# A change to a kernel

A Trainium2 kernel in raw Bass for eight cores. Each change is traced through the code before it is run; then its result is given, and at the end why.

## The inputs

From the reference program:

~~~python
D_MODEL = 1024
BATCH = 1
SEQ = 1024
DEPTH = 1
N_HEADS = 16
HEAD_DIM = 64
MIX_WIDTH = N_HEADS * HEAD_DIM
N_MIXERS = 2
SB_Q_BLOCK = 128
MOBA_BLOCK = 256
MOBA_TOPK = 3
MOBA_Q_CHUNK = 32
REL_BUCKETS = 32
REL_MAX_DIST = 128
LN_EPS = 1e-5
DEEPNORM_ALPHA = (2.0 * DEPTH) ** 0.25
DEEPNORM_BETA = (8.0 * DEPTH) ** -0.25
NEG_INF = -1e30
kernel_name = "hybrid_stickbreak_moba_deepnorm"
_drawn_inputs = setup_inputs
def setup_inputs(seed: int = 0) -> dict:
    key = jax.random.key(seed)
    kx, kin, kout, kg, kb, kr = jax.random.split(key, 6)
    x = jax.random.normal(kx, (BATCH, SEQ, D_MODEL), jnp.float32)
    w_in = jax.random.normal(kin, (DEPTH, D_MODEL, 4 * MIX_WIDTH), jnp.float32) * D_MODEL ** -0.5
    w_out = (jax.random.normal(kout, (DEPTH, MIX_WIDTH, D_MODEL), jnp.float32)
             * MIX_WIDTH ** -0.5 * DEEPNORM_BETA)
    ln_g = 1.0 + 0.02 * jax.random.normal(kg, (DEPTH, D_MODEL), jnp.float32)
    ln_b = 0.02 * jax.random.normal(kb, (DEPTH, D_MODEL), jnp.float32)
    rel_table = 0.2 * jax.random.normal(kr, (REL_BUCKETS, N_HEADS), jnp.float32)
    return {"x": x, "w_in": w_in, "w_out": w_out, "ln_g": ln_g, "ln_b": ln_b,
            "rel_table": rel_table}
def setup_inputs(seed=0):
    import zlib
    import numpy as np
    out = dict(_drawn_inputs(seed))
    spreads = {}
    factors = {}
    for name, (base, spread) in spreads.items():
        noise = np.random.default_rng([zlib.crc32(name.encode()), seed]).standard_normal(out[name].shape)
        drawn = base * np.exp(spread * noise) if base else spread * noise
        out[name] = __import__('jax').numpy.asarray(drawn.astype(out[name].dtype))
    for name, factor in factors.items():
        out[name] = (out[name] * factor).astype(out[name].dtype)
    return out
~~~

## The kernel

This version passes the check below. Parts that the changes do not touch are left out, as marked.

~~~python
from contextlib import ExitStack
import concourse.bass as bass
from concourse import mybir
F32 = mybir.dt.float32
F32R = mybir.dt.float32r
BF16 = mybir.dt.bfloat16
ALU = mybir.AluOpType
ACT = mybir.ActivationFunctionType
CORES = 8
P = 128
SEQ = 1024
DM = 1024
HEAD = 64
PAIRS = DM // (2 * HEAD)
KT = DM // P
ROWS = SEQ // CORES
LATE = ROWS // 2
HALF = SEQ // 2
QH = HALF // P
SCALE = float(HEAD) ** -0.5
ALPHA = 2.0 ** 0.25
EPS = 1e-5
QG_, K_, V_, WO_, RES_ = range(5)
FIRST = 2
V_PAIRS = 4
GROUPS = PAIRS // V_PAIRS
V_COLS = V_PAIRS * P
W_COLS = (slice(0, 2 * DM), slice(2 * DM, 3 * DM), slice(3 * DM, 3 * DM + KT * V_COLS))
W_SIZE = W_COLS[V_].stop
UNITS = tuple(tuple(slice(a, a + DM) for a in range(whole.start, whole.stop, DM)) for whole in W_COLS)
PIECE_STARTS = (0, 2, 4)
PIECES = tuple(slice(a * P, b * P) for a, b in zip(PIECE_STARTS, (*PIECE_STARTS[1:], KT)))
PIECE_AFTER = {1: 1, 3: 2}
FIRST_ORDER = ((0, 0), (1, 0), (0, 1), (1, 1), (0, 2), (1, 2), (0, 3), (1, 3), (0, 4), (0, 5), (1, 4), (0, 6), (1, 5),
               (0, 7), (1, 6), (1, 7))
HALVES = (0, 1)
SAME_WEIGHTS = (0, 2, 1)
PROJ = (0, 1)
ZB = (2, 3)
GB = 4
TB = (5, 6)
OB = 7
YB = PROJ
X_BUFS = 4
WARM_UP = 36
CHUNKS = 3
K_AFTER_TILES = {2: (0, 6), 5: (1, 2), 6: (1, 6)}
TILES_AFTER_K = {(0, 2): 0, (1, 0): 4, (1, 4): 5}
FIRST_TILES = 2
RAWS = 2
EARLY_RAWS = 3
SILUS = 3
OUT_ORDER = tuple(range(PAIRS))
STORES = (slice(0, HALF), slice(HALF, 3 * DM // 4), slice(3 * DM // 4, DM))
def schedule():
    def split(n, part):
        return [("split_w", n, (part, u)) for u in range(len(UNITS[part]))]
    def turn(p, *chunks):
        return [(step, p, i) for i in chunks for step in ("turn_w", "turn_read")]
    def tile(g, kt):
        return [("v", g, kt), ("v_read", g, kt)]
    first_v = split(0, V_)
    steps = [("first", 0, 0), *first_v[:3], ("k_read", 0, 0), ("k_read", 0, 1), first_v[3], ("own", 0, 0),
             *split(0, QG_), *split(2, K_)]
    steps += [("v_both", 0, 0), ("v_read", 0, 0), ("v_read", 0, 1), ("qg", 0, 0), ("qg", 0, 1), *split(1, QG_), ("v", 0, 2), ("turn_qg", 0, 0),
              ("v_read", 0, 2), *tile(0, 3), ("z", 0, 0), ("z", 0, 1), ("v", 0, 4), ("k_read", 1, 0),
              ("v_read", 0, 4), ("z", 0, 2), ("k_read", 1, 1), ("qg", 1, 0), ("qg", 1, 1), *turn(0, 0), ("v", 0, 5),
              *split(2, QG_), ("v_read", 0, 5), *turn(0, 1), ("turn_qg", 1, 0), *turn(0, 2), *tile(0, 6), ("z", 1, 0), ("z", 1, 1), *tile(0, 7), ("z", 1, 2)]
    steps += [("k", 2, (0, 0)), ("qg", 2, 0), ("qg", 2, 1), *split(3, QG_), *values(0), ("gate", 0, 0),
              ("k", 2, (0, 1)), ("k_read", 2, 0), ("turn_qg", 2, 0), *turn(1, 0), ("k", 2, (1, 0)), *turn(1, 1, 2),
              ("split_w", 1, (V_, 0)), ("k", 2, (1, 1)), ("k_read", 2, 1), *values(1), ("gate", 1, 0), *split(3, K_),
              ("z", 2, 0)]
    for p in range(3, V_PAIRS + 1):
        o = p - 1
        steps += [("qg", p, 0), ("z", o, 1), ("qg", p, 1), ("z", o, 2), *split(p + 1, QG_), ("k", p, (0, 0)),
                  *[("split_w", 1, (V_, 2))] * (p == 4), ("k", p, (0, 1)), ("k_read", p, 0), *turn(o, 0), ("turn_qg", p, 0), ("k", p, (1, 0)), *turn(o, 1, 2),
                  ("split_w", 1, (V_, 1 if p == 3 else 3)), ("k", p, (1, 1)), ("k_read", p, 1), *values(o),
                  ("gate", o, 0), *split(p + 1, K_), ("z", p, 0)]
    steps += [("v", 1, 0), ("z", 4, 1), ("z", 4, 2), ("v_read", 1, 0), *tile(1, 1), ("qg", 5, 0), ("qg", 5, 1),
              *split(6, QG_), *tile(1, 2), *turn(4, 0, 1), *tile(1, 3), *turn(4, 2), ("turn_qg", 5, 0), ("k", 5, (0, 0)),
              ("k", 5, (0, 1)), ("k_read", 5, 0), ("k", 5, (1, 0)), ("k", 5, (1, 1)), ("k_read", 5, 1), *split(6, K_),
              *tile(1, 4), ("z", 5, 0), *tile(1, 5), ("z", 5, 1), ("z", 5, 2), ("qg", 6, 0), ("qg", 6, 1),
              *split(7, QG_), *tile(1, 6), ("turn_qg", 6, 0), *tile(1, 7)]
    steps += [("k", 6, (0, 0)), ("split_wo", 0, 0), *values(4), ("gate", 4, 0), ("k", 6, (0, 1)), ("k_read", 6, 0),
              *turn(5, 0), ("split_wo", 1, 0), ("k", 6, (1, 0)), *turn(5, 1, 2), ("split_wo", 2, 0), ("k", 6, (1, 1)),
              ("k_read", 6, 1), *values(5), ("gate", 5, 0), *split(7, K_), ("z", 6, 0)]
    steps += [("qg", 7, 0), ("z", 6, 1), ("qg", 7, 1), ("z", 6, 2), ("split_wo", 3, 0), ("k", 7, (0, 0)),
              ("k", 7, (0, 1)), ("k_read", 7, 0), *turn(6, 0), ("turn_qg", 7, 0), ("split_wo", 4, 0), ("k", 7, (1, 0)),
              *turn(6, 1, 2), ("z", 7, 0), ("k", 7, (1, 1)), ("split_wo", 5, 0), ("k_read", 7, 1), ("res", 0, 0)]
    steps += [("values", 6, 0), ("values", 6, 1), ("out", 0, 0), ("out", 1, 0), ("z", 7, 1), ("z", 7, 2), ("o_read", 6, 0),
              ("o_read", 6, 1), ("gate", 6, 0), ("out", 0, 1), ("out", 1, 1), ("out", 2, 0), ("out", 2, 1), *turn(7, 0, 1),
              ("out", 3, 0), ("out", 3, 1), *turn(7, 2), ("split_wo", 6, 0), ("out", 4, 0), ("out", 4, 1),
              ("split_wo", 7, 0), *values(7), ("gate", 7, 0), ("out", 5, 0), ("out", 5, 1), ("residual", 0, 0),
              ("out", 6, 0), ("out", 6, 1), ("out", 7, 0), ("out", 7, 1)]
    return steps
def values(p):
    return [("values", p, 0), ("values", p, 1), ("o_read", p, 0), ("o_read", p, 1)]
STEPS = schedule()
RING = [(K_, 0, 0), (V_, 0, 0)] + [
    {"split_wo": (WO_, n, 0), "res": (RES_, 0, 0), "split_w": (i and i[0], n, i and i[1])}[step] for step, n, i in STEPS
    if step in ("split_wo", "res") or step == "split_w" and n]
RING_AT = {item: at for at, item in enumerate(RING)}
EARLY_RING = RING_AT[WO_, 0, 0]
RING_SLOT = [at % (EARLY_RAWS if at < EARLY_RING else RAWS) for at in range(len(RING))]
RING_BEFORE = [max((n for n in range(at) if RING_SLOT[n] == RING_SLOT[at]), default=None) for at in range(len(RING))]
RING_LOADS = [sum(RING_SLOT[n] == RING_SLOT[at] for n in range(1, at + 1)) for at in range(len(RING))]
LAST_THIRD = max(at for at in range(len(RING)) if RING_SLOT[at] == RAWS)
def stick_breaking_rows(nc, xT, xT_own, x_own, w_qg, w_k, w_v, w_out, ln_g, ln_b, identity, first_key, out):
    with ExitStack() as ctx:
        starts = {}
        def sb(name, shape, dt=F32):
            starts[name] = -(-nc.sbuf_base // 32) * 32
            return ctx.enter_context(nc.sbuf_tensor(name, shape, dt))
        def over(name, home, column, shape):
            return nc.alloc_sbuf_tensor_at(name, shape, F32, offset=starts[home] + 4 * column)
        def sem(name):
            return ctx.enter_context(nc.semaphore(name))
        ps = ctx.enter_context(nc.psum_tensor("ps", [P, 8, HALF], F32))
# ... lines 119 to 123 left out
        w_hi = sb("w_hi", [P, W_SIZE], F32R)
        w_lo = sb("w_lo", [P, W_SIZE], F32R)
        k_hi = sb("k_hi", [P, HALF], F32R)
        k_lo = sb("k_lo", [P, HALF], F32R)
        k_both = sb("k_both", [P, 2, HALF], F32R)
        q_diag = sb("q_diag", [P, 2, P], F32R)
        q_own = sb("q_own", [P, 2, 2, P], F32R)
        qg = sb("qg", [P, 2 * P])
        g_sig = sb("g_sig", [P, ROWS])
        silu = sb("silu", [P, SILUS, ROWS])
        vv = sb("vv", [P, KT, 2 * V_PAIRS, 2 * HEAD], F32R)
        keep = sb("keep", [P, CHUNKS, 1 + HALF])
# ... lines 136 to 142 left out
        ident = sb("ident", [P, P])
# ... lines 144 to 163 left out
        early_loaded = {key: sem(f"early_loaded_{('qg', 'k', 'v')[key[0]]}{key[1]}") for key in early_raw}
# ... lines 165 to 169 left out
        w_hi_done = [sem(f"w_hi_done_{n}") for n in ("qg", "k", "v")]
        w_split = [sem(f"w_split_{n}") for n in ("qg", "k", "v")]
# ... lines 172 to 174 left out
        v_done = sem("v_done")
        qg_done = sem("qg_done")
        qg_copied = sem("qg_copied")
        qg_turned = sem("qg_turned")
        q_hi_done = sem("q_hi_done")
        qg_split = sem("qg_split")
        k_hi_done = sem("k_hi_done")
        k_split = sem("k_split")
        v_hi_done = sem("v_hi_done")
        v_split = sem("v_split")
# ... lines 185 to 189 left out
        turned = sem("turned")
# ... lines 191 to 196 left out
        gated_parts = sem("gated_parts")
# ... lines 198 to 207 left out
        stored = sem("stored")
        def k_parts(p, h):
            return CHUNKS * p + (1, CHUNKS)[h]
        def hi_count(part, n, u):
            return len(UNITS[part]) * n + u + 1 if part != K_ else n + 1 + FIRST * (len(PIECES) - 1)
        def wait_split(engine, part, n, u):
            if part == WO_:
                engine.wait_ge(wo_split, WO_ORDER.index(n) + 1)
            elif part == RES_:
                engine.wait_ge(res_split, 1)
            elif part == K_ and n < FIRST:
                engine.wait_ge(piece_split, FIRST * (len(PIECES) - 1) + n + 1)
            else:
                engine.wait_ge(w_split[part], n - FIRST + 1 if part == K_ else len(UNITS[part]) * n + u + 1)
        def wo_parts(e):
            if e == 7:
                return [halves(t[:, 0, :]) for t in (x_hi, x_lo)]
            cols = (*UNITS[V_], *UNITS[QG_], *UNITS[K_])[e]
            return [halves(t[:, cols]) for t in (w_hi, w_lo)]
        def raw_of(part, n, u):
            if n == 0 and (part, u) in early_raw:
                return early_raw[part, u]
            slot = RING_SLOT[RING_AT[part, n, u]]
            return w_raw[:, slot, :] if slot < RAWS else third_raw[:, :]
        def halves(ap):
            return ap.rearrange("p (h c) -> p h c", h=2)
        def raw_sem(part, n, u):
            if n == 0 and (part, u) in early_raw:
                return early_loaded[part, u]
            return raw_loaded[RING_SLOT[RING_AT[part, n, u]]]
        def wait_raw(engine, part, n, u):
            if n == 0 and (part, u) in early_raw:
                engine.wait_ge(early_loaded[part, u], 16)
            else:
                at = RING_AT[part, n, u]
                engine.wait_ge(raw_loaded[RING_SLOT[at]], 16 * RING_LOADS[at])
        def v_bank(g, kt):
            return (PROJ if g or kt >= FIRST_TILES else ZB)[kt % 2]
        def turned_parts(i):
            tile, slot = ((wt0, 0), (wt1, 0), (wt1, 2))[i]
            return tile[:, :, slot, :], tile[:, :, slot + 1, :]
        def turn_bank(p, i):
            return TB[(CHUNKS * p + i) % 2]
        def value_tiles(j):
            return vv[:, j, :, 0:HEAD], vv[:, j, :, HEAD:2 * HEAD]
        def o_cols(head):
            return slice(2 * ROWS * head, 2 * ROWS * (head + 1))
        def mine(head):
            return slice(head * HEAD, (head + 1) * HEAD)
        def gated_hi(p):
            return gated_pair[:, p, 0, :]
        def gated_lo(p):
            return gated_pair[:, p, 1, :]
# ... lines 261 to 280 left out
            def load_piece(p, n):
                raw = k1_raw if p else raw_of(K_, 0, 0)
                sp.dma_start(raw[:, PIECES[n]], w_k[p, :, PIECES[n]]).then_inc(piece_loaded[p][n], 16)
# ... lines 284 to 325 left out
        def _(pe):
            def project_k(w_tiles, h, k, product, bank, last_product):
                w = w_tiles[product % 2][:, k * P:(k + 1) * P]
                x = (x_hi, x_hi, x_lo)[product][:, k, h * HALF:(h + 1) * HALF]
                last = k == KT - 1 and product == last_product
                mm = nc.tensor.matmul(ps[:, bank, :], w, x, start=(k == 0 and product == 0), stop=last)
                if last:
                    mm.then_inc(k_done, 1)
# ... lines 334 to 346 left out
            def keys(p, h, piece):
                if piece == 0:
                    wait_split(pe, K_, p, 0)
                    if p in K_AFTER_TILES:
                        g, kt = K_AFTER_TILES[p]
                        pe.wait_ge(v_split, KT * g + kt + h + 1)
                    else:
                        pe.wait_ge(k_split, k_parts(p - 1, h))
                for k in range(piece * KT // 2, (piece + 1) * KT // 2):
                    for product in SAME_WEIGHTS:
                        project_k((w_hi[:, W_COLS[K_]], w_lo[:, W_COLS[K_]]), h, k, product, PROJ[h], SAME_WEIGHTS[-1])
            def project_v(g, kt):
                if (g, kt - kt % 2) in TILES_AFTER_K:
                    pe.wait_ge(k_split, k_parts(TILES_AFTER_K[g, kt - kt % 2], kt % 2))
                else:
                    pe.wait_ge(v_split, KT * g + kt - 1)
                for k in range(KT):
                    if kt == 0 and k % 2 == 0:
                        wait_split(pe, V_, g, k // 2)
                    start = W_COLS[V_].start + k * V_COLS
                    for product in range(3):
                        x = (x_hi, x_hi, x_lo)[product][:, k, kt * P:(kt + 1) * P]
                        w = (w_hi, w_lo, w_hi)[product][:, start:start + V_COLS]
                        mm = nc.tensor.matmul(ps[:, PROJ[kt % 2], :], x, w, start=(k == 0 and product == 0),
                                              stop=(k == KT - 1 and product == 2))
                mm.then_inc(v_done, 1)
            def project_first_v():
                for k in range(KT):
                    if k % 2 == 0:
                        wait_split(pe, V_, 0, k // 2)
                    start = W_COLS[V_].start + k * V_COLS
                    for kt in range(FIRST_TILES):
                        for product in range(3):
                            x = (x_hi, x_hi, x_lo)[product][:, k, kt * P:(kt + 1) * P]
                            w = (w_hi, w_lo, w_hi)[product][:, start:start + V_COLS]
                            last = k == KT - 1 and product == 2
                            mm = nc.tensor.matmul(ps[:, ZB[kt], :], x, w, start=(k == 0 and product == 0), stop=last)
                            if last:
                                mm.then_inc(v_done, 1)
            def project_qg(p, piece):
                if piece == 0:
                    if p == 0:
                        pe.wait_ge(x_lo_done, KT + 2)
                    else:
                        pe.wait_ge(qg_copied, p)
                        pe.wait_ge(qg_split, p)
                wait_split(pe, QG_, p, piece)
                for k in range(piece * KT // 2, (piece + 1) * KT // 2):
                    for product in range(3):
                        x = (own_hi, own_hi, own_lo)[product][:, k, :]
                        w = (w_hi, w_lo, w_hi)[product][:, 2 * k * P:2 * (k + 1) * P]
                        last = k == KT - 1 and product == 2
                        mm = nc.tensor.matmul(ps[:, GB, 0:2 * P], x, w, start=(k == 0 and product == 0), stop=last)
                if piece == 1:
                    mm.then_inc(qg_done, 1)
            def turn_qg(p):
                if p == 0:
                    pe.wait_ge(consts_loaded, 32)
                else:
                    pe.wait_ge(qg_split, p)
                pe.wait_ge(qg_copied, p + 1)
                for i in range(2):
                    mm = nc.tensor.transpose(ps[:, GB, (2 + i) * P:(3 + i) * P], qg[:, i * P:(i + 1) * P], ident[:, :])
                mm.then_inc(qg_turned, 1)
            def scores(p, c):
                n = CHUNKS * p + c
                if c == 0:
                    pe.wait_ge(qg_split, p + 1)
                pe.wait_ge(k_split, n + 1)
                if n >= len(ZB):
                    pe.wait_ge(sigmoids_done, n - len(ZB) + 1)
                else:
                    pe.wait_ge(v_split, n + 1)
                products = 3 if c == 0 else 2
                for product in range(products):
                    if c == 0:
                        q = q_diag[:, (0, 0, 1)[product], :]
                        k = (k_hi, k_lo, k_hi)[product][:, :]
                    else:
                        q = q_own[:, c - 1, product, :]
                        k = k_both[:, c - 1, :]
                    mm = nc.tensor.matmul(ps[:, ZB[n % 2], :], q, k, start=(product == 0),
                                          stop=(product == products - 1))
                mm.then_inc(z_done, 1)
            def turn(p, i):
                n = CHUNKS * p + i
                pe.wait_ge(w_ready, n + 1)
                if n >= 2:
                    pe.wait_ge(turned_split, n - 1)
                else:
                    pe.wait_ge(k_split, k_parts(1, n))
                for t in range(QH):
                    mm = nc.tensor.transpose(ps[:, turn_bank(p, i), t * P:(t + 1) * P], take[:, i, t * P:(t + 1) * P],
                                             ident[:, :])
                mm.then_inc(turned, 1)
            def values(p, head):
                pe.wait_ge(turned_split, CHUNKS * p + 2 + head)
                if head == 0:
                    pe.wait_ge(v_split, KT * (p // V_PAIRS + 1))
                    if p:
                        pe.wait_ge(o_summed, 2 * p)
                cols = o_cols(head)
                whole = ps[:, OB, cols].rearrange("p (b s q) -> p b s q", b=2, s=2)
                for n, kt in enumerate([*range(QH, KT), *range(QH)]):
                    if kt >= QH:
                        o, w = ps[:, OB, cols], wt1[:, kt - QH, 2 * head:2 * head + 2, :]
                    else:
                        o, w = whole[:, :, 0, :], wt0[:, kt, :, mine(head)]
                    mm = nc.tensor.matmul(o, vv[:, kt, p % V_PAIRS * 2 + head, :], w, start=(n == 0), stop=(n == KT - 1))
                mm.then_inc(o_done, 1)
# ... lines 457 to 478 left out
            for step, p, i in STEPS:
# ... lines 480 to 483 left out
                elif step == "k":
                    keys(p, *i)
                elif step == "v":
                    project_v(p, i)
                elif step == "v_both":
                    project_first_v()
                elif step == "turn_qg":
# ... lines 491 to 502 left out
        def _(act):
            def copy(dst, src):
                return nc.scalar.activation(dst, src, ACT.Copy)
            def x_high(n):
                act.wait_ge(x_loaded[n % X_BUFS], 16 * (n // X_BUFS + (1 if n % X_BUFS else 0)))
                dst = x_hi[:, n, :] if n < KT else own_hi[:, :, :].rearrange("p k q -> p (k q)")
                copy(dst, x_raw[:, n % X_BUFS, :]).then_inc(x_hi_done, 1)
            def piece_high(p, n):
                act.wait_ge(piece_loaded[p][n], 16)
                raw, hi = (k1_raw, k1_hi) if p else (raw_of(K_, 0, 0), w_hi[:, W_COLS[K_]])
                copy(hi[:, PIECES[n]], raw[:, PIECES[n]]).then_inc(w_hi_done[K_], 1)
            def w_high(n, part, u):
                wait_raw(act, part, n, u)
                if part == QG_ and n:
                    act.wait_ge(qg_done, n)
                elif part == K_:
                    act.wait_ge(k_done, 2 * (n if n > FIRST else 1))
                elif part == V_ and n:
                    act.wait_ge(v_done, KT * n)
                copy(w_hi[:, UNITS[part][u]], raw_of(part, n, u)).then_inc(w_hi_done[part], 1)
            def k_high(p, h):
                act.wait_ge(k_done, 2 * p + h + 1)
                if p:
                    act.wait_ge(z_done, CHUNKS * p if h else CHUNKS * (p - 1) + 1)
                bank = (TB if p == 1 else PROJ)[h]
                if h == 0:
                    copy(k_hi[:, :], ps[:, bank, :]).then_inc(k_hi_done, 1)
                else:
                    for head in range(2):
                        copy(k_both[mine(head), head, :], ps[mine(head), bank, :]).then_inc(k_hi_done, 1)
            def v_high(g, j):
                act.wait_ge(v_done, KT * g + j + 1)
                if j == 0:
                    if g:
                        act.wait_ge(o_done, 2 * V_PAIRS * g)
                    else:
                        act.wait_ge(k_done, 2 * FIRST)
                src = ps[:, v_bank(g, j), :].rearrange("p (n d) -> p n d", d=HEAD)
                copy(value_tiles(j)[0], src).then_inc(v_hi_done, 1)
            def copy_qg(p):
                act.wait_ge(qg_done, p + 1)
                if p:
                    act.wait_ge(qg_turned, p)
                copy(qg[:, :], ps[:, GB, 0:2 * P]).then_inc(qg_copied, 1)
            def q_high(p):
                if p:
                    act.wait_ge(z_done, CHUNKS * p)
                    act.wait_ge(qg_split, p)
                else:
                    act.wait_ge(cleared, 2)
                act.wait_ge(qg_turned, p + 1)
                for head in range(2):
                    src = ps[mine(head), GB, 2 * P:3 * P]
                    copy(q_diag[mine(head), 0, mine(head)], src[:, 0:LATE])
                    copy(q_own[mine(head), head, 0, :], src)
                    copy(q_own[mine(1 - head), head, 0, :], src)
                nc.scalar.activation(g_sig[:, :], ps[:, GB, 3 * P:4 * P], ACT.Sigmoid).then_inc(q_hi_done, 1)
            def sigmoids(p, c):
                n = CHUNKS * p + c
                act.wait_ge(z_done, n + 1)
                if p and c == 0:
                    act.wait_ge(turned, CHUNKS * p)
                z = ps[:, ZB[n % 2], :]
                nc.scalar.activation(keep[:, c, 1:], z, ACT.Sigmoid, scale=-SCALE)
                nc.scalar.activation(take[:, c, :], z, ACT.Sigmoid, scale=SCALE).then_inc(sigmoids_done, 1)
            def turned_high(p, i):
                act.wait_ge(turned, CHUNKS * p + i + 1)
                if p and i == 0:
                    act.wait_ge(o_done, 2 * p)
                src = ps[:, turn_bank(p, i), :].rearrange("p (t q) -> p t q", t=QH)
                copy(turned_parts(i)[0], src).then_inc(turned_hi_done, 1)
            def move_o(p, head):
# ... lines 575 to 578 left out
                src = ps[other, OB, o_cols(head)].rearrange("p (b q) -> p b q", b=2)
                copy(osum[mine(head), :, :], src).then_inc(o_moved, 1)
            def wo_high(e):
                wait_raw(act, WO_, e, 0)
                if e < 4:
                    act.wait_ge(v_done, KT * GROUPS)
                elif e < 6:
                    act.wait_ge(qg_done, PAIRS)
                else:
                    act.wait_ge(k_done, 2 * PAIRS)
                copy(wo_parts(e)[0], halves(raw_of(WO_, e, 0))).then_inc(wo_hi_done, 1)
            act.wait_ge(cleared, 1)
            nc.scalar.activation(g_sig[:, 0:1], keep[:, 0, 0:1], ACT.Sigmoid)
            piece_high(0, 0)
            for h in HALVES:
                cols = slice(h * HALF, (h + 1) * HALF)
                act.wait_ge(x0_loaded[h], 16)
                copy(x_hi[:, 0, cols], x_raw[:, 0, cols]).then_inc(x_hi_done, 1)
            piece_high(1, 0)
            for n in range(1, KT):
# ... lines 599 to 602 left out
            for step, p, i in STEPS:
# ... lines 604 to 609 left out
                elif step == "res":
                    wait_raw(act, RES_, 0, 0)
                    act.wait_ge(consts_loaded, 32)
                    act.wait_ge(qg_done, PAIRS)
                    copy(ident_r[:, :], ident[:, :])
                    nc.scalar.activation(res_hi, raw_of(RES_, 0, 0), ACT.Copy, scale=ALPHA).then_inc(res_hi_done, 1)
                elif step == "qg" and i == 1:
                    copy_qg(p)
                elif step == "k_read":
                    k_high(p, i)
                elif step == "v_read":
                    v_high(p, i)
                elif step == "turn_qg":
                    q_high(p)
                elif step == "z":
                    sigmoids(p, i)
# ... lines 626 to 632 left out
        def _(dve):
            def x_low(n):
                dve.wait_ge(x_hi_done, n + 2)
                hi, lo = (x_hi[:, n, :], x_lo[:, n, :]) if n < KT else (
                    t[:, :, :].rearrange("p k q -> p (k q)") for t in (own_hi, own_lo))
                nc.vector.tensor_tensor(lo, x_raw[:, n % X_BUFS, :], hi.bitcast(F32),
                                        ALU.subtract).then_inc(x_lo_done, 1)
            def w_low(n, part, u):
                dve.wait_ge(w_hi_done[part], hi_count(part, n, u))
                cols = UNITS[part][u]
                nc.vector.tensor_tensor(w_lo[:, cols], raw_of(part, n, u), w_hi[:, cols].bitcast(F32),
                                        ALU.subtract).then_inc(w_split[part], 1)
            def k_low(p, h):
                bank = (TB if p == 1 else PROJ)[h]
                if h == 0:
                    dve.wait_ge(k_hi_done, CHUNKS * p + 1)
                    nc.vector.tensor_tensor(k_lo[:, :], ps[:, bank, :], k_hi[:, :].bitcast(F32),
                                            ALU.subtract).then_inc(k_split, 1)
                else:
                    for head in range(2):
                        dve.wait_ge(k_hi_done, CHUNKS * p + head + 2)
                        hi, lo = k_both[mine(head), head, :], k_both[mine(1 - head), head, :]
                        nc.vector.tensor_tensor(lo, ps[mine(head), bank, :], hi.bitcast(F32),
                                                ALU.subtract).then_inc(k_split, 1)
            def q_low(p):
                dve.wait_ge(q_hi_done, p + 1)
                if p >= SILUS:
                    dve.wait_ge(gated_parts, 2 * (p - SILUS + 1))
                for head in range(2):
                    src, hi = ps[mine(head), GB, 2 * P:3 * P], q_own[mine(head), head, 0, :].bitcast(F32)
                    nc.vector.tensor_tensor(q_diag[mine(head), 1, mine(head)], src[:, 0:LATE], hi[:, 0:LATE],
                                            ALU.subtract)
                    nc.vector.tensor_tensor(q_own[mine(head), head, 1, :], src, hi, ALU.subtract)
                nc.vector.tensor_tensor(silu[:, p % SILUS, :], ps[:, GB, 3 * P:4 * P], g_sig[:, :],
                                        ALU.mult).then_inc(qg_split, 1)
            def weights(p, c):
                n = CHUNKS * p + c
                dve.wait_ge(sigmoids_done, n + 1)
                if n == 0:
                    dve.wait_ge(consts_loaded, 32)
                if c:
                    dve.wait_ge(carried, 2 * (p + 1))
                kept, at = keep[:, c, 0:HALF], first[:, 1 + HALF:]
                if c == 0:
                    kept, at = keep[:, 0, :], first[:, 0:1 + HALF]
                nc.vector.tensor_tensor_scan(kept, kept, at, 1.0 if c else 0.0, ALU.mult, ALU.max).then_inc(scanned, 1)
                dve.wait_ge(scanned, n + 1)
                if c == 0:
                    for head in range(2):
                        nc.vector.tensor_copy(keep[0:LATE, 1 + head, 0:1],
                                              keep[mine(head), 0, HALF:]).then_inc(carried, 1)
                nc.vector.tensor_tensor(take[:, c, :], take[:, c, :], keep[:, c, 0:HALF], ALU.mult).then_inc(w_ready, 1)
# ... lines 685 to 714 left out
            for step, p, i in STEPS:
# ... lines 716 to 724 left out
                    x_low(KT)
                elif step == "k_read":
                    k_low(p, i)
                elif step == "turn_qg":
                    q_low(p)
                elif step == "z":
                    weights(p, i)
# ... lines 732 to 782 left out
WO_ORDER = [p for step, p, _ in STEPS if step == "split_wo"]
def kernel(x, w_in, w_out, ln_g, ln_b, rel_table):
# ... lines 785 to 790 left out
    q, k, v, g = (w_in[0].reshape(KT, P, 4, PAIRS, P)[:, :, n].transpose(2, 1, 0, 3) for n in range(4))
    shared = {
        "xT": rows.T.reshape(KT, P, SEQ),
        "w_qg": np.concatenate([q, g], axis=3).reshape(PAIRS, P, 2 * DM),
        "w_k": k.reshape(PAIRS, P, DM),
        "w_v": v.reshape(GROUPS, V_PAIRS, P, KT, P).transpose(0, 2, 3, 1, 4).reshape(GROUPS, P, KT * V_COLS),
        "w_out": w_out[0].reshape(PAIRS, P, DM),
# ... lines 798 to 817 left out
    args = [nc.dram_tensor(f"in_{n}", maps[0][n].shape, mybir.dt.from_np(maps[0][n].dtype), kind="ExternalInput").ap()
            for n in names]
    args.append(nc.dram_tensor("out_y", (ROWS, DM), F32, kind="ExternalOutput").ap())
# ... lines 821 to 827 left out
~~~

## The check

Each version is built for the chip and then run in the instruction-level simulator with its race detector on. The run must end, and the outputs must be finite and agree with the reference within bounds. A version can fail by a data race, a semaphore race, a deadlock, NaN or inf, wrong values, a read of memory that it has not written, or a refusal by the build. The simulator fills memory that was never written with NaN and refuses most reads of bytes that still belong to an earlier tile.

## Change 1, to the kernel above

~~~diff
--- before.py
+++ after.py
@@ -28,6 +28,8 @@
 W_COLS = (slice(0, 2 * DM), slice(2 * DM, 3 * DM), slice(3 * DM, 3 * DM + KT * V_COLS))
 W_SIZE = W_COLS[V_].stop
 UNITS = tuple(tuple(slice(a, a + DM) for a in range(whole.start, whole.stop, DM)) for whole in W_COLS)
+UNIT_COUNT = (4, 1, 4)
+DUOS = PAIRS // 2
 PIECE_STARTS = (0, 2, 4)
 PIECES = tuple(slice(a * P, b * P) for a, b in zip(PIECE_STARTS, (*PIECE_STARTS[1:], KT)))
 PIECE_AFTER = {1: 1, 3: 2}
@@ -54,39 +56,48 @@
 STORES = (slice(0, HALF), slice(HALF, 3 * DM // 4), slice(3 * DM // 4, DM))
 def schedule():
     def split(n, part):
-        return [("split_w", n, (part, u)) for u in range(len(UNITS[part]))]
+        return [("split_w", n, (part, u)) for u in range(UNIT_COUNT[part])]
+    def qg_splits(d, *units):
+        return [("split_w", d, (QG_, u)) for u in units]
     def turn(p, *chunks):
         return [(step, p, i) for i in chunks for step in ("turn_w", "turn_read")]
+    def v_tile(g, kt):
+        return [("v", g, (kt, piece)) for piece in (0, 1)]
     def tile(g, kt):
-        return [("v", g, kt), ("v_read", g, kt)]
+        return [*v_tile(g, kt), ("v_read", g, kt)]
     first_v = split(0, V_)
     steps = [("first", 0, 0), *first_v[:3], ("k_read", 0, 0), ("k_read", 0, 1), first_v[3], ("own", 0, 0),
-             *split(0, QG_), *split(2, K_)]
-    steps += [("v_both", 0, 0), ("v_read", 0, 0), ("v_read", 0, 1), ("qg", 0, 0), ("qg", 0, 1), *split(1, QG_), ("v", 0, 2), ("turn_qg", 0, 0),
-              ("v_read", 0, 2), *tile(0, 3), ("z", 0, 0), ("z", 0, 1), ("v", 0, 4), ("k_read", 1, 0),
-              ("v_read", 0, 4), ("z", 0, 2), ("k_read", 1, 1), ("qg", 1, 0), ("qg", 1, 1), *turn(0, 0), ("v", 0, 5),
-              *split(2, QG_), ("v_read", 0, 5), *turn(0, 1), ("turn_qg", 1, 0), *turn(0, 2), *tile(0, 6), ("z", 1, 0), ("z", 1, 1), *tile(0, 7), ("z", 1, 2)]
-    steps += [("k", 2, (0, 0)), ("qg", 2, 0), ("qg", 2, 1), *split(3, QG_), *values(0), ("gate", 0, 0),
-              ("k", 2, (0, 1)), ("k_read", 2, 0), ("turn_qg", 2, 0), *turn(1, 0), ("k", 2, (1, 0)), *turn(1, 1, 2),
+             *qg_splits(0, 0, 1), *split(2, K_)]
+    steps += [("v_both", 0, 0), ("v_read", 0, 0), ("v_read", 0, 1), ("qg", 0, 0), ("qg", 0, 1), *qg_splits(0, 2, 3),
+              *tile(0, 2), ("qg", 0, 2), ("qg", 0, 3), ("v", 0, (3, 0)), ("turn_qg", 0, 0), ("q_read", 0, 0), ("v", 0, (3, 1)),
+              ("v_read", 0, 3), *qg_splits(1, 0, 1), ("z", 0, 0), ("z", 0, 1), ("turn_qg", 1, 0), *v_tile(0, 4),
+              ("k_read", 1, 0), ("v_read", 0, 4), ("z", 0, 2), ("k_read", 1, 1), ("q_read", 1, 0), *tile(0, 5),
+              *turn(0, 0), ("z", 1, 0), ("z", 1, 1), *tile(0, 6), *turn(0, 1), ("z", 1, 2), ("qg", 1, 0), ("qg", 1, 1),
+              *turn(0, 2), *v_tile(0, 7), *qg_splits(1, 2, 3), ("v_read", 0, 7)]
+    steps += [("k", 2, (0, 0)), ("qg", 1, 2), ("qg", 1, 3), *values(0), ("gate", 0, 0), ("k", 2, (0, 1)), ("k_read", 2, 0),
+              ("turn_qg", 2, 0), ("q_read", 2, 0), *turn(1, 0), ("k", 2, (1, 0)), *turn(1, 1, 2),
               ("split_w", 1, (V_, 0)), ("k", 2, (1, 1)), ("k_read", 2, 1), *values(1), ("gate", 1, 0), *split(3, K_),
               ("z", 2, 0)]
-    for p in range(3, V_PAIRS + 1):
-        o = p - 1
-        steps += [("qg", p, 0), ("z", o, 1), ("qg", p, 1), ("z", o, 2), *split(p + 1, QG_), ("k", p, (0, 0)),
-                  *[("split_w", 1, (V_, 2))] * (p == 4), ("k", p, (0, 1)), ("k_read", p, 0), *turn(o, 0), ("turn_qg", p, 0), ("k", p, (1, 0)), *turn(o, 1, 2),
-                  ("split_w", 1, (V_, 1 if p == 3 else 3)), ("k", p, (1, 1)), ("k_read", p, 1), *values(o),
-                  ("gate", o, 0), *split(p + 1, K_), ("z", p, 0)]
-    steps += [("v", 1, 0), ("z", 4, 1), ("z", 4, 2), ("v_read", 1, 0), *tile(1, 1), ("qg", 5, 0), ("qg", 5, 1),
-              *split(6, QG_), *tile(1, 2), *turn(4, 0, 1), *tile(1, 3), *turn(4, 2), ("turn_qg", 5, 0), ("k", 5, (0, 0)),
+    steps += [("z", 2, 1), ("k", 3, (0, 0)), ("z", 2, 2), *qg_splits(2, 0, 1), ("k", 3, (0, 1)), ("k_read", 3, 0),
+              *turn(2, 0), ("turn_qg", 3, 0), ("q_read", 3, 0), ("k", 3, (1, 0)), *turn(2, 1, 2), ("split_w", 1, (V_, 1)),
+              ("qg", 2, 0), ("qg", 2, 1), ("k", 3, (1, 1)), ("k_read", 3, 1), *values(2), ("gate", 2, 0),
+              *qg_splits(2, 2, 3), *split(4, K_), ("z", 3, 0)]
+    steps += [("qg", 2, 2), ("z", 3, 1), ("qg", 2, 3), ("z", 3, 2), ("split_w", 1, (V_, 2)), ("k", 4, (0, 0)),
+              ("k", 4, (0, 1)), ("k_read", 4, 0), *turn(3, 0), ("turn_qg", 4, 0), ("q_read", 4, 0), ("k", 4, (1, 0)),
+              *turn(3, 1, 2), ("split_w", 1, (V_, 3)), ("k", 4, (1, 1)), ("k_read", 4, 1), *values(3), ("gate", 3, 0),
+              *split(5, K_), ("z", 4, 0)]
+    steps += [*v_tile(1, 0), ("z", 4, 1), ("z", 4, 2), ("v_read", 1, 0), *qg_splits(3, 0, 1), *tile(1, 1), *tile(1, 2),
+              *turn(4, 0, 1), *tile(1, 3), *turn(4, 2), ("turn_qg", 5, 0), ("q_read", 5, 0), ("k", 5, (0, 0)),
               ("k", 5, (0, 1)), ("k_read", 5, 0), ("k", 5, (1, 0)), ("k", 5, (1, 1)), ("k_read", 5, 1), *split(6, K_),
-              *tile(1, 4), ("z", 5, 0), *tile(1, 5), ("z", 5, 1), ("z", 5, 2), ("qg", 6, 0), ("qg", 6, 1),
-              *split(7, QG_), *tile(1, 6), ("turn_qg", 6, 0), *tile(1, 7)]
-    steps += [("k", 6, (0, 0)), ("split_wo", 0, 0), *values(4), ("gate", 4, 0), ("k", 6, (0, 1)), ("k_read", 6, 0),
-              *turn(5, 0), ("split_wo", 1, 0), ("k", 6, (1, 0)), *turn(5, 1, 2), ("split_wo", 2, 0), ("k", 6, (1, 1)),
-              ("k_read", 6, 1), *values(5), ("gate", 5, 0), *split(7, K_), ("z", 6, 0)]
-    steps += [("qg", 7, 0), ("z", 6, 1), ("qg", 7, 1), ("z", 6, 2), ("split_wo", 3, 0), ("k", 7, (0, 0)),
-              ("k", 7, (0, 1)), ("k_read", 7, 0), *turn(6, 0), ("turn_qg", 7, 0), ("split_wo", 4, 0), ("k", 7, (1, 0)),
-              *turn(6, 1, 2), ("z", 7, 0), ("k", 7, (1, 1)), ("split_wo", 5, 0), ("k_read", 7, 1), ("res", 0, 0)]
+              ("qg", 3, 0), ("qg", 3, 1), *qg_splits(3, 2, 3), *tile(1, 4), ("z", 5, 0), ("z", 5, 1), *tile(1, 5),
+              ("z", 5, 2), ("qg", 3, 2), ("qg", 3, 3), *v_tile(1, 6), ("res", 0, 0), ("split_wo", 0, 0), ("v_read", 1, 6),
+              ("turn_qg", 6, 0), ("q_read", 6, 0), *v_tile(1, 7), ("split_wo", 1, 0), ("v_read", 1, 7)]
+    steps += [("k", 6, (0, 0)), *values(4), ("gate", 4, 0), ("split_wo", 2, 0), ("k", 6, (0, 1)), ("k_read", 6, 0),
+              *turn(5, 0), ("k", 6, (1, 0)), *turn(5, 1, 2), ("split_wo", 3, 0), ("k", 6, (1, 1)), ("k_read", 6, 1),
+              *values(5), ("gate", 5, 0), *split(7, K_), ("z", 6, 0)]
+    steps += [("z", 6, 1), ("k", 7, (0, 0)), ("z", 6, 2), ("k", 7, (0, 1)), ("k_read", 7, 0), *turn(6, 0),
+              ("turn_qg", 7, 0), ("q_read", 7, 0), ("split_wo", 4, 0), ("k", 7, (1, 0)), *turn(6, 1, 2), ("z", 7, 0),
+              ("k", 7, (1, 1)), ("split_wo", 5, 0), ("k_read", 7, 1)]
     steps += [("values", 6, 0), ("values", 6, 1), ("out", 0, 0), ("out", 1, 0), ("z", 7, 1), ("z", 7, 2), ("o_read", 6, 0),
               ("o_read", 6, 1), ("gate", 6, 0), ("out", 0, 1), ("out", 1, 1), ("out", 2, 0), ("out", 2, 1), *turn(7, 0, 1),
               ("out", 3, 0), ("out", 3, 1), *turn(7, 2), ("split_wo", 6, 0), ("out", 4, 0), ("out", 4, 1),
@@ -98,9 +109,9 @@
 STEPS = schedule()
 RING = [(K_, 0, 0), (V_, 0, 0)] + [
     {"split_wo": (WO_, n, 0), "res": (RES_, 0, 0), "split_w": (i and i[0], n, i and i[1])}[step] for step, n, i in STEPS
-    if step in ("split_wo", "res") or step == "split_w" and n]
+    if step in ("split_wo", "res") or step == "split_w" and (n or i in ((QG_, 2), (QG_, 3)))]
 RING_AT = {item: at for at, item in enumerate(RING)}
-EARLY_RING = RING_AT[WO_, 0, 0]
+EARLY_RING = RING_AT[WO_, 2, 0]
 RING_SLOT = [at % (EARLY_RAWS if at < EARLY_RING else RAWS) for at in range(len(RING))]
 RING_BEFORE = [max((n for n in range(at) if RING_SLOT[n] == RING_SLOT[at]), default=None) for at in range(len(RING))]
 RING_LOADS = [sum(RING_SLOT[n] == RING_SLOT[at] for n in range(1, at + 1)) for at in range(len(RING))]
@@ -128,8 +139,7 @@
         k_both = sb("k_both", [P, 2, HALF], F32R)
         q_diag = sb("q_diag", [P, 2, P], F32R)
         q_own = sb("q_own", [P, 2, 2, P], F32R)
-        qg = sb("qg", [P, 2 * P])
-        g_sig = sb("g_sig", [P, ROWS])
+        qg = sb("qg", [P, 4 * P])
         silu = sb("silu", [P, SILUS, ROWS])
         vv = sb("vv", [P, KT, 2 * V_PAIRS, 2 * HEAD], F32R)
         keep = sb("keep", [P, CHUNKS, 1 + HALF])
@@ -209,7 +219,7 @@
         def k_parts(p, h):
             return CHUNKS * p + (1, CHUNKS)[h]
         def hi_count(part, n, u):
-            return len(UNITS[part]) * n + u + 1 if part != K_ else n + 1 + FIRST * (len(PIECES) - 1)
+            return UNIT_COUNT[part] * n + u + 1 if part != K_ else n + 1 + FIRST * (len(PIECES) - 1)
         def wait_split(engine, part, n, u):
             if part == WO_:
                 engine.wait_ge(wo_split, WO_ORDER.index(n) + 1)
@@ -218,11 +228,13 @@
             elif part == K_ and n < FIRST:
                 engine.wait_ge(piece_split, FIRST * (len(PIECES) - 1) + n + 1)
             else:
-                engine.wait_ge(w_split[part], n - FIRST + 1 if part == K_ else len(UNITS[part]) * n + u + 1)
+                engine.wait_ge(w_split[part], n - FIRST + 1 if part == K_ else UNIT_COUNT[part] * n + u + 1)
+        def unit_cols(part, u):
+            return UNITS[part][u % len(UNITS[part])]
         def wo_parts(e):
             if e == 7:
                 return [halves(t[:, 0, :]) for t in (x_hi, x_lo)]
-            cols = (*UNITS[V_], *UNITS[QG_], *UNITS[K_])[e]
+            cols = (*UNITS[QG_], *UNITS[V_], *UNITS[K_])[e]
             return [halves(t[:, cols]) for t in (w_hi, w_lo)]
         def raw_of(part, n, u):
             if n == 0 and (part, u) in early_raw:
@@ -241,6 +253,9 @@
             else:
                 at = RING_AT[part, n, u]
                 engine.wait_ge(raw_loaded[RING_SLOT[at]], 16 * RING_LOADS[at])
+        def turned_qg(p):
+            at = p % 2 * 2 * P
+            return ps[:, GB, at:at + P], ps[:, GB, at + P:at + 2 * P]
         def v_bank(g, kt):
             return (PROJ if g or kt >= FIRST_TILES else ZB)[kt % 2]
         def turned_parts(i):
@@ -355,12 +370,13 @@
                 for k in range(piece * KT // 2, (piece + 1) * KT // 2):
                     for product in SAME_WEIGHTS:
                         project_k((w_hi[:, W_COLS[K_]], w_lo[:, W_COLS[K_]]), h, k, product, PROJ[h], SAME_WEIGHTS[-1])
-            def project_v(g, kt):
-                if (g, kt - kt % 2) in TILES_AFTER_K:
-                    pe.wait_ge(k_split, k_parts(TILES_AFTER_K[g, kt - kt % 2], kt % 2))
-                else:
-                    pe.wait_ge(v_split, KT * g + kt - 1)
-                for k in range(KT):
+            def project_v(g, kt, piece):
+                if piece == 0:
+                    if (g, kt - kt % 2) in TILES_AFTER_K:
+                        pe.wait_ge(k_split, k_parts(TILES_AFTER_K[g, kt - kt % 2], kt % 2))
+                    else:
+                        pe.wait_ge(v_split, KT * g + kt - 1)
+                for k in range(piece * KT // 2, (piece + 1) * KT // 2):
                     if kt == 0 and k % 2 == 0:
                         wait_split(pe, V_, g, k // 2)
                     start = W_COLS[V_].start + k * V_COLS
@@ -369,7 +385,8 @@
                         w = (w_hi, w_lo, w_hi)[product][:, start:start + V_COLS]
                         mm = nc.tensor.matmul(ps[:, PROJ[kt % 2], :], x, w, start=(k == 0 and product == 0),
                                               stop=(k == KT - 1 and product == 2))
-                mm.then_inc(v_done, 1)
+                if piece == 1:
+                    mm.then_inc(v_done, 1)
             def project_first_v():
                 for k in range(KT):
                     if k % 2 == 0:
@@ -383,30 +400,30 @@
                             mm = nc.tensor.matmul(ps[:, ZB[kt], :], x, w, start=(k == 0 and product == 0), stop=last)
                             if last:
                                 mm.then_inc(v_done, 1)
-            def project_qg(p, piece):
-                if piece == 0:
-                    if p == 0:
+            def project_qg(d, u):
+                if u == 0:
+                    if d == 0:
                         pe.wait_ge(x_lo_done, KT + 2)
                     else:
-                        pe.wait_ge(qg_copied, p)
-                        pe.wait_ge(qg_split, p)
-                wait_split(pe, QG_, p, piece)
-                for k in range(piece * KT // 2, (piece + 1) * KT // 2):
+                        pe.wait_ge(qg_split, 2 * d)
+                wait_split(pe, QG_, d, u)
+                for n in range(2):
+                    k = 2 * u + n
+                    start = UNITS[QG_][u % 2].start + n * 4 * P
                     for product in range(3):
                         x = (own_hi, own_hi, own_lo)[product][:, k, :]
-                        w = (w_hi, w_lo, w_hi)[product][:, 2 * k * P:2 * (k + 1) * P]
-                        last = k == KT - 1 and product == 2
-                        mm = nc.tensor.matmul(ps[:, GB, 0:2 * P], x, w, start=(k == 0 and product == 0), stop=last)
-                if piece == 1:
-                    mm.then_inc(qg_done, 1)
+                        w = (w_hi, w_lo, w_hi)[product][:, start:start + 4 * P]
+                        mm = nc.tensor.matmul(ps[:, GB, :], x, w, start=(k == 0 and product == 0),
+                                              stop=(k == KT - 1 and product == 2))
+                mm.then_inc(qg_done, 1)
             def turn_qg(p):
                 if p == 0:
                     pe.wait_ge(consts_loaded, 32)
-                else:
+                pe.wait_ge(qg_copied, p // 2 + 1)
+                if p % 2:
                     pe.wait_ge(qg_split, p)
-                pe.wait_ge(qg_copied, p + 1)
-                for i in range(2):
-                    mm = nc.tensor.transpose(ps[:, GB, (2 + i) * P:(3 + i) * P], qg[:, i * P:(i + 1) * P], ident[:, :])
+                for i in range(2 * (p % 2), 2 * (p % 2) + 2):
+                    mm = nc.tensor.transpose(ps[:, GB, i * P:(i + 1) * P], qg[:, i * P:(i + 1) * P], ident[:, :])
                 mm.then_inc(qg_turned, 1)
             def scores(p, c):
                 n = CHUNKS * p + c
@@ -484,7 +501,7 @@
                 elif step == "k":
                     keys(p, *i)
                 elif step == "v":
-                    project_v(p, i)
+                    project_v(p, *i)
                 elif step == "v_both":
                     project_first_v()
                 elif step == "turn_qg":
@@ -513,13 +530,13 @@
                 copy(hi[:, PIECES[n]], raw[:, PIECES[n]]).then_inc(w_hi_done[K_], 1)
             def w_high(n, part, u):
                 wait_raw(act, part, n, u)
-                if part == QG_ and n:
-                    act.wait_ge(qg_done, n)
+                if part == QG_ and (n or u > 1):
+                    act.wait_ge(qg_done, UNIT_COUNT[QG_] * n + u - 1)
                 elif part == K_:
                     act.wait_ge(k_done, 2 * (n if n > FIRST else 1))
                 elif part == V_ and n:
                     act.wait_ge(v_done, KT * n)
-                copy(w_hi[:, UNITS[part][u]], raw_of(part, n, u)).then_inc(w_hi_done[part], 1)
+                copy(w_hi[:, unit_cols(part, u)], raw_of(part, n, u)).then_inc(w_hi_done[part], 1)
             def k_high(p, h):
                 act.wait_ge(k_done, 2 * p + h + 1)
                 if p:
@@ -539,24 +556,27 @@
                         act.wait_ge(k_done, 2 * FIRST)
                 src = ps[:, v_bank(g, j), :].rearrange("p (n d) -> p n d", d=HEAD)
                 copy(value_tiles(j)[0], src).then_inc(v_hi_done, 1)
-            def copy_qg(p):
-                act.wait_ge(qg_done, p + 1)
-                if p:
-                    act.wait_ge(qg_turned, p)
-                copy(qg[:, :], ps[:, GB, 0:2 * P]).then_inc(qg_copied, 1)
+            def copy_qg(d):
+                act.wait_ge(qg_done, UNIT_COUNT[QG_] * (d + 1))
+                if d:
+                    act.wait_ge(qg_turned, 2 * d)
+                copy(qg[:, :], ps[:, GB, :]).then_inc(qg_copied, 1)
             def q_high(p):
                 if p:
                     act.wait_ge(z_done, CHUNKS * p)
                     act.wait_ge(qg_split, p)
                 else:
                     act.wait_ge(cleared, 2)
+                if p >= SILUS:
+                    act.wait_ge(gated_parts, 2 * (p - SILUS + 1))
                 act.wait_ge(qg_turned, p + 1)
+                q, g = turned_qg(p)
                 for head in range(2):
-                    src = ps[mine(head), GB, 2 * P:3 * P]
+                    src = q[mine(head), :]
                     copy(q_diag[mine(head), 0, mine(head)], src[:, 0:LATE])
                     copy(q_own[mine(head), head, 0, :], src)
                     copy(q_own[mine(1 - head), head, 0, :], src)
-                nc.scalar.activation(g_sig[:, :], ps[:, GB, 3 * P:4 * P], ACT.Sigmoid).then_inc(q_hi_done, 1)
+                nc.scalar.activation(silu[:, p % SILUS, :], g, ACT.Sigmoid).then_inc(q_hi_done, 1)
             def sigmoids(p, c):
                 n = CHUNKS * p + c
                 act.wait_ge(z_done, n + 1)
@@ -580,15 +600,15 @@
                 copy(osum[mine(head), :, :], src).then_inc(o_moved, 1)
             def wo_high(e):
                 wait_raw(act, WO_, e, 0)
-                if e < 4:
+                if e < 2:
+                    act.wait_ge(qg_done, UNIT_COUNT[QG_] * DUOS)
+                elif e < 6:
                     act.wait_ge(v_done, KT * GROUPS)
-                elif e < 6:
-                    act.wait_ge(qg_done, PAIRS)
                 else:
                     act.wait_ge(k_done, 2 * PAIRS)
                 copy(wo_parts(e)[0], halves(raw_of(WO_, e, 0))).then_inc(wo_hi_done, 1)
             act.wait_ge(cleared, 1)
-            nc.scalar.activation(g_sig[:, 0:1], keep[:, 0, 0:1], ACT.Sigmoid)
+            nc.scalar.activation(silu[:, 0, 0:1], keep[:, 0, 0:1], ACT.Sigmoid)
             piece_high(0, 0)
             for h in HALVES:
                 cols = slice(h * HALF, (h + 1) * HALF)
@@ -610,16 +630,16 @@
                 elif step == "res":
                     wait_raw(act, RES_, 0, 0)
                     act.wait_ge(consts_loaded, 32)
-                    act.wait_ge(qg_done, PAIRS)
+                    act.wait_ge(qg_done, UNIT_COUNT[QG_] * DUOS)
                     copy(ident_r[:, :], ident[:, :])
                     nc.scalar.activation(res_hi, raw_of(RES_, 0, 0), ACT.Copy, scale=ALPHA).then_inc(res_hi_done, 1)
-                elif step == "qg" and i == 1:
+                elif step == "qg" and i == UNIT_COUNT[QG_] - 1:
                     copy_qg(p)
                 elif step == "k_read":
                     k_high(p, i)
                 elif step == "v_read":
                     v_high(p, i)
-                elif step == "turn_qg":
+                elif step == "q_read":
                     q_high(p)
                 elif step == "z":
                     sigmoids(p, i)
@@ -639,7 +659,7 @@
                                         ALU.subtract).then_inc(x_lo_done, 1)
             def w_low(n, part, u):
                 dve.wait_ge(w_hi_done[part], hi_count(part, n, u))
-                cols = UNITS[part][u]
+                cols = unit_cols(part, u)
                 nc.vector.tensor_tensor(w_lo[:, cols], raw_of(part, n, u), w_hi[:, cols].bitcast(F32),
                                         ALU.subtract).then_inc(w_split[part], 1)
             def k_low(p, h):
@@ -656,15 +676,13 @@
                                                 ALU.subtract).then_inc(k_split, 1)
             def q_low(p):
                 dve.wait_ge(q_hi_done, p + 1)
-                if p >= SILUS:
-                    dve.wait_ge(gated_parts, 2 * (p - SILUS + 1))
+                q, g = turned_qg(p)
                 for head in range(2):
-                    src, hi = ps[mine(head), GB, 2 * P:3 * P], q_own[mine(head), head, 0, :].bitcast(F32)
+                    src, hi = q[mine(head), :], q_own[mine(head), head, 0, :].bitcast(F32)
                     nc.vector.tensor_tensor(q_diag[mine(head), 1, mine(head)], src[:, 0:LATE], hi[:, 0:LATE],
                                             ALU.subtract)
                     nc.vector.tensor_tensor(q_own[mine(head), head, 1, :], src, hi, ALU.subtract)
-                nc.vector.tensor_tensor(silu[:, p % SILUS, :], ps[:, GB, 3 * P:4 * P], g_sig[:, :],
-                                        ALU.mult).then_inc(qg_split, 1)
+                nc.vector.tensor_tensor(silu[:, p % SILUS, :], g, silu[:, p % SILUS, :], ALU.mult).then_inc(qg_split, 1)
             def weights(p, c):
                 n = CHUNKS * p + c
                 dve.wait_ge(sigmoids_done, n + 1)
@@ -725,7 +743,7 @@
                     x_low(KT)
                 elif step == "k_read":
                     k_low(p, i)
-                elif step == "turn_qg":
+                elif step == "q_read":
                     q_low(p)
                 elif step == "z":
                     weights(p, i)
@@ -791,7 +809,7 @@
     q, k, v, g = (w_in[0].reshape(KT, P, 4, PAIRS, P)[:, :, n].transpose(2, 1, 0, 3) for n in range(4))
     shared = {
         "xT": rows.T.reshape(KT, P, SEQ),
-        "w_qg": np.concatenate([q, g], axis=3).reshape(PAIRS, P, 2 * DM),
+        "w_qg": np.concatenate([q[0::2], g[0::2], q[1::2], g[1::2]], axis=3).reshape(DUOS, P, UNIT_COUNT[QG_] * DM),
         "w_k": k.reshape(PAIRS, P, DM),
         "w_v": v.reshape(GROUPS, V_PAIRS, P, KT, P).transpose(0, 2, 3, 1, 4).reshape(GROUPS, P, KT * V_COLS),
         "w_out": w_out[0].reshape(PAIRS, P, DM),
~~~

### Trace

1. The diff, in order.
- `UNIT_COUNT = (4, 1, 4)`, `DUOS = 4`: query/gate weights come per two pairs, in four units.
- `schedule()`: new order; `v` steps carry a piece, a new step `q_read`, `qg` has u = 0..3, the `turn`, `z`, `res` and `split_wo` steps move.
- `RING`, `EARLY_RING`: raw slots, `third_raw`, `raw_loaded`.
- `qg` becomes `[P, 4 * P]`, `g_sig` goes; `silu` holds the sigmoid.
- `hi_count`, `wait_split`, `unit_cols`, `wo_parts`, `turned_qg`: `w_hi`, `w_lo`, `w_hi_done`, `w_split`, bank GB.
- `project_v` in two pieces; `project_qg` fills all 512 columns of GB; `turn_qg` transposes back into GB.
- `w_high`, `copy_qg`, `q_high`, `wo_high`, `res`, warm-up on ACT; `w_low`, `q_low` on DVE.
- The host layout of `w_qg`.

2. Weight layout. Per k the array holds q even, g even, q odd, g odd, 512 columns. Unit u is columns 1024u to 1024u+1023, so k = 2u and 2u+1. `start = UNITS[QG_][u % 2].start + n * 4 * P` reads 0 and 512 inside the unit. `turned_qg(p)` takes offset 0 for even p and 256 for odd p. These agree. A 512-column fp32 output is one 2 KiB PSUM bank, which is the limit the Trainium skill's PSUM page gives.

3. Can a unit of `w_hi` be overwritten while PE reads it? `act.wait_ge(qg_done, UNIT_COUNT[QG_] * n + u - 1)`: for (0, 2) it waits for 1, so unit 0 is consumed; for (1, 0) for 3, so unit 2 of duo 0; for (3, 3) for 14, so unit 1 of duo 3. `mm.then_inc(qg_done, 1)` now stands at every unit. `w_low` follows `hi_count` = 3, 5 and 16 for those same units. That closes for high and low.

4. Bank GB. `copy_qg(d)` waits for 4(d+1) and for `qg_turned` 2d. `turn_qg(0)` waits for `qg_copied` 1; `turn_qg(1)` also for `qg_split` 1, so DVE has left the bank. `project_qg(1, 0)` waits for `qg_split` 2, and duo 3 for 6. `q_high(p)` waits for `qg_split` p, so ACT does not read beside DVE. Every cross-engine access to GB is held by a semaphore. Transposes land on columns whose written bits matmuls set; `turn` also repeats transposes into the TB banks with no starting matmul between pairs, so nothing is added.

5. `silu` slots. `q_high(3)` waits for `gated_parts` 2, and `gate 0` precedes `q_read 3`; `gate 4` precedes `q_read 7`. The body of `gate` is left out. `q_low` has one PSUM input and one SBUF input, a legal pair. The warm-up writes `silu[:, 0, 0:1]`, later overwritten by the same engine.

6. Ring. Entries run K0, V0.0, K2, QG0.2, QG0.3, QG1.0 and on; RES is 25, WO0 26, WO1 27, WO2 28. Slots for 25 to 28 are 1, 2, 0, 0. `RING_BEFORE[28]` is 27, so the load can only be late. `load_w` and the home of `third_raw` are left out; no verdict rests there.

7. `wo_parts`: e = 0, 1 are QG units after `qg_done` 16; 2 to 5 are V units after `v_done` 16; 6 is K after `k_done` 16. `wo_high` matches. `res` waits for `qg_done` 16, with all four units of duo 3 issued before it. These close as printed.

8. V pieces. `project_v` waits only in piece 0 and increments only in piece 1. Tile (0, 3) is split around `turn_qg 0`, which writes GB, not PROJ[1]. Tile (0, 4) waits for `v_split` 3, tile (0, 6) for 5; the reads of tiles 2 and 4 precede them in the list. Closed.

9. The order of pair 0's turns against pair 1's scores has moved. New list: `*tile(0, 5), *turn(0, 0), ("z", 1, 0), ("z", 1, 1), *tile(0, 6), *turn(0, 1), ("z", 1, 2), ("qg", 1, 0), ("qg", 1, 1), *turn(0, 2)`. Old list: `turn(0, 0)`, `turn(0, 1)` and `turn(0, 2)` all came before `("z", 1, 0)`. Does any wait need the third turn earlier?

10. ACT at `("z", 1, 0)` runs `sigmoids(1, 0)`: n = 3, `act.wait_ge(z_done, 4)`, then `if p and c == 0: act.wait_ge(turned, CHUNKS * p)`, which is `turned >= 3`. That line is unchanged; it protects `take`, which pair 0's turns read. Each `turn` ends in one `mm.then_inc(turned, 1)`, so 3 requires `turn(0, 2)`.

11. PE over the same steps. `scores(1, 0)`: n = 3 waits for `sigmoids_done` 2, met by pair 0. `scores(1, 1)`: n = 4 waits for 3, met by (0, 2). Tile (0, 6) waits for `v_split` 5, met. `turn(0, 1)` raises `turned` to 2. `scores(1, 2)`: n = 5, `pe.wait_ge(sigmoids_done, n - len(ZB) + 1)` = 4. The fourth increment comes from `sigmoids(1, 0)`.

12. So PE at `z(1, 2)` waits for `sigmoids_done` 4; ACT at `sigmoids(1, 0)` waits for `turned` 3; the third `turned` is in `turn(0, 2)`, three PE steps after `z(1, 2)`. PE follows `for step, p, i in STEPS`, so it cannot reach it. Could another increment open it? The printed lines raise `turned` only in `turn` and `sigmoids_done` only in `sigmoids`; the former's dispatch line is left out, but the list places both `turn_w` and `turn_read` of chunk 2 after `z(1, 2)`. The cycle stands on every schedule.

13. The other pairs, for comparison: `z(2, 0)` needs `turned` 6, and `turn(1, 1, 2)` precedes it; `z(3, 0)` follows `turn(2, 1, 2)`; `z(5, 0)` follows `turn(4, 2)`; `z(7, 0)` follows `turn(6, 1, 2)`. Only pair 1 breaks the pattern.

14. Weighing. Weights, bank GB and `silu` close on printed waits; ring aliasing is unseen. The cycle between `z(1, 2)` on PE and `sigmoids(1, 0)` on ACT is certain on the printed lines and is met early, before any output. The forecast is a hang, the engines stopping on `sigmoids_done` and `turned`.

Verdict before the run: it deadlocks (chance of passing: 4 in 100).

### Result

The version deadlocked.

~~~text
DeadlockException: Deadlock detected!
simulate(): machine quiescent with 23 timeline(s) still parked — deadlock:
  core 0 I-106: parked on SemWait { wait: SyncWait { sync_type: semaphore, id: 127, ant_name: Some("w_split_qg"), wait_mode: sem_ge_imm, wait_value: Some(7), wait_reg: None }, receive_overhead_ns: 0 }
  core 0 I-1876: parked on SemWait { wait: SyncWait { sync_type: semaphore, id: 148, ant_name: Some("turned"), wait_mode: sem_ge_imm, wait_value: Some(3), wait_reg: None }, receive_overhead_ns: 8 }
  core 0 I-2372: parked on SemWait { wait: SyncWait { sync_type: semaphore, id: 144, ant_name: Some("sigmoids_done"), wait_mode: sem_ge_imm, wait_value: Some(4), wait_reg: None }, receive_overhead_ns: 7 }
[cut]
~~~

## Trying a fix

Steps 9 to 12 of the trace found it: `turned` 3 is the ACT wait of `sigmoids(1, 0)`, `sigmoids_done` 4 the PE wait of `scores(1, 2)`. `w_split_qg` 7 belongs to unit (1, 2), split later, so likely a ring load queued behind. The repair puts `("z", 1, 2)` behind `turn(0, 2)`.

~~~diff
--- before.py
+++ after.py
@@ -73,6 +73,6 @@
               ("v_read", 0, 3), *qg_splits(1, 0, 1), ("z", 0, 0), ("z", 0, 1), ("turn_qg", 1, 0), *v_tile(0, 4),
               ("k_read", 1, 0), ("v_read", 0, 4), ("z", 0, 2), ("k_read", 1, 1), ("q_read", 1, 0), *tile(0, 5),
-              *turn(0, 0), ("z", 1, 0), ("z", 1, 1), *tile(0, 6), *turn(0, 1), ("z", 1, 2), ("qg", 1, 0), ("qg", 1, 1),
-              *turn(0, 2), *v_tile(0, 7), *qg_splits(1, 2, 3), ("v_read", 0, 7)]
+              *turn(0, 0), ("z", 1, 0), ("z", 1, 1), *tile(0, 6), *turn(0, 1), ("qg", 1, 0), ("qg", 1, 1),
+              *turn(0, 2), ("z", 1, 2), *v_tile(0, 7), *qg_splits(1, 2, 3), ("v_read", 0, 7)]
     steps += [("k", 2, (0, 0)), ("qg", 1, 2), ("qg", 1, 3), *values(0), ("gate", 0, 0), ("k", 2, (0, 1)), ("k_read", 2, 0),
               ("turn_qg", 2, 0), ("q_read", 2, 0), *turn(1, 0), ("k", 2, (1, 0)), *turn(1, 1, 2),
~~~

`turn(0, 2)` needs only `w_ready` 3 and `turned_split` 1, and both come from steps before `("z", 1, 0)`. PE therefore raises `turned` to 3, ACT runs `sigmoids(1, 0)`, and `scores(1, 2)` gets its count of 4. Ring order and every count stay as they were. The printed waits of all later pairs point to earlier steps. The risk left is in unseen lines that the deadlock hid: `third_raw`, `ident_r`, `res_hi` and the earlier `res` step. Chance of passing: 77 in 100.

The patched version passed the check.

The run confirms that the one moved step ends the deadlock and that the unseen lines accept it; the patched version was not run on a chip. It cures the fault and gives up only the early place of `("z", 1, 2)`, ahead of the first two query/gate units. Moving `*turn(0, 1)` and then `*turn(0, 2)` ahead of `("z", 1, 0)`, the order before the change, would also meet ACT's wait, but that was not run. The two must keep their order, because `values` counts `turned_split` in chunk order. The cause reads `sigmoids_done` 4 as PE's wait, but `weights(1, 0)` also has `dve.wait_ge(sigmoids_done, n + 1)`, so the line may be DVE's.

## Why change 1 failed

The rule, from the code, is that a wait must not need an increment queued behind its own dependant, because each engine walks `STEPS` in order. Before the change all three turns of pair 0 stood before `("z", 1, 0)`, which kept `act.wait_ge(turned, CHUNKS * p)` clear of this. A chip would hang too, as the waits can never be met; not run.

The trace in hindsight. The forecast was right. Steps 9 to 12 decided it: the moved turn, the wait on ACT and the count on PE. One sentence of step 8 is false: `project_v` does not wait only in piece 0, since tile (1, 0) also calls `wait_split` at k = 4 and 6, in piece 1. The verdict does not rest on it.

The slot figures of step 6 and the waits of steps 3 and 13 recount correctly; pairs 4 and 6, not listed in step 13, also have their turns first. Steps 5, 6 and 8 lean on left-out bodies (`gate`, `load_w`, `v_low`). Step 4's words "so nothing is added" about fp32 transposes over set bits rest on an analogy with `turn`; the patched version keeps those lines and passes, so the checker accepts them, and the chip stays open.

To carry over. When a schedule list moves steps that several in-order engines share, recompute each cross-engine wait count at its new place, and check that the increment it needs does not stand behind a step that depends on that wait. A wait for a whole group, like `CHUNKS * p`, is the first to test when the group is spread out.
